# A change to a kernel

A Trainium2 kernel in raw Bass. Each change is traced through the code before it is run; then its result is given, and at the end why.

## The inputs

From the reference program:

~~~python
D_MODEL = 1024
BATCH = 1
SEQ = 2048
DEPTH = 1
CHUNK = 64
D_MIX = D_MODEL
HEAD_DIM = 64
D_ATTN = D_MIX // 2
N_Q_HEADS = D_ATTN // HEAD_DIM
N_KV_HEADS = 2
Q_PER_KV = N_Q_HEADS // N_KV_HEADS
WINDOW = 128
WINDOW_CHUNKS = WINDOW // CHUNK
ROPE_THETA = 500000.0
ROPE_DIM = HEAD_DIM // 4
D_CONV = D_MIX - D_ATTN
CONV_WIDTH = 31
D_FF = 2816
FFN_CONV_WIDTH = 3
LN_EPS = 1e-5
ALPHA = (2.0 * DEPTH) ** 0.25
BETA = (8.0 * DEPTH) ** -0.25
Q_END = N_Q_HEADS * HEAD_DIM
K_END = Q_END + N_KV_HEADS * HEAD_DIM
V_END = K_END + N_KV_HEADS * HEAD_DIM
D_IN = V_END + 2 * D_CONV
MAX_POS_OFFSET = 100000
kernel_name = "hymba_conformer_swa_sink_convffn_deepnorm"
_drawn_inputs = setup_inputs
def setup_inputs(seed: int = 0) -> dict:
    key = jax.random.key(seed)
    ks = jax.random.split(key, 20)
    f32 = jnp.float32
    L = DEPTH
    def nrm(k, shape, scale):
        return jax.random.normal(k, shape, f32) * scale
    x = jax.random.normal(ks[0], (BATCH, SEQ, D_MODEL), f32)
    offsets = jax.random.randint(ks[1], (BATCH, 1), 0, MAX_POS_OFFSET, dtype=jnp.int32)
    positions = offsets + jnp.arange(SEQ, dtype=jnp.int32)[None, :]
    in_ln_g = 1.0 + nrm(ks[2], (D_MODEL,), 0.02)
    in_ln_b = nrm(ks[3], (D_MODEL,), 0.02)
    col_scale = jnp.concatenate([jnp.ones((K_END,), f32),
                                 jnp.full((V_END - K_END,), BETA, f32),
                                 jnp.ones((D_IN - V_END,), f32)])
    w_in = nrm(ks[4], (L, D_MODEL, D_IN), D_MODEL ** -0.5) * col_scale
    sinks = nrm(ks[5], (L, N_Q_HEADS), 0.5)
    conv_w = nrm(ks[6], (L, CONV_WIDTH, D_CONV), CONV_WIDTH ** -0.5)
    conv_b = nrm(ks[7], (L, D_CONV), 0.02)
    conv_ln_g = 1.0 + nrm(ks[8], (L, D_CONV), 0.02)
    conv_ln_b = nrm(ks[9], (L, D_CONV), 0.02)
    w_o = nrm(ks[10], (L, D_MIX, D_MODEL), BETA * D_MIX ** -0.5)
    ln1_g = 1.0 + nrm(ks[11], (L, D_MODEL), 0.02)
    ln1_b = nrm(ks[12], (L, D_MODEL), 0.02)
    w_up = nrm(ks[13], (L, D_MODEL, 2 * D_FF), D_MODEL ** -0.5)
    ffn_conv_w = nrm(ks[14], (L, FFN_CONV_WIDTH, 2 * D_FF), FFN_CONV_WIDTH ** -0.5)
    ffn_conv_b = nrm(ks[15], (L, 2 * D_FF), 0.02)
    w_down = nrm(ks[16], (L, D_FF, D_MODEL), BETA * D_FF ** -0.5)
    ln2_g = 1.0 + nrm(ks[17], (L, D_MODEL), 0.02)
    ln2_b = nrm(ks[18], (L, D_MODEL), 0.02)
    return {"x": x, "positions": positions, "in_ln_g": in_ln_g, "in_ln_b": in_ln_b,
            "w_in": w_in, "sinks": sinks, "conv_w": conv_w, "conv_b": conv_b,
            "conv_ln_g": conv_ln_g, "conv_ln_b": conv_ln_b, "w_o": w_o,
            "ln1_g": ln1_g, "ln1_b": ln1_b, "w_up": w_up, "ffn_conv_w": ffn_conv_w,
            "ffn_conv_b": ffn_conv_b, "w_down": w_down, "ln2_g": ln2_g, "ln2_b": ln2_b}
def setup_inputs(seed=0):
    import zlib
    import numpy as np
    out = dict(_drawn_inputs(seed))
    spreads = {}
    factors = {'in_ln_b': 2.818,
     'sinks': 64.0,
     'conv_b': 6.649,
     'conv_ln_g': 8.0,
     'conv_ln_b': 21.428,
     'ln1_g': 2.698,
     'ln1_b': 2.759,
     'ffn_conv_b': 6.421,
     'ln2_g': 8.2,
     'ln2_b': 8.342}
    for name, (base, spread) in spreads.items():
        noise = np.random.default_rng([zlib.crc32(name.encode()), seed]).standard_normal(out[name].shape)
        drawn = base * np.exp(spread * noise) if base else spread * noise
        out[name] = __import__('jax').numpy.asarray(drawn.astype(out[name].dtype))
    for name, factor in factors.items():
        out[name] = (out[name] * factor).astype(out[name].dtype)
    return out
~~~

## The kernel

This version passes the check below. Parts that the changes do not touch are left out, as marked.

~~~python
from contextlib import ExitStack
import numpy as np
import concourse.bass as bass
from concourse import mybir
F32 = mybir.dt.float32
F32R = mybir.dt.float32r
I32 = mybir.dt.int32
ALU = mybir.AluOpType
ACT = mybir.ActivationFunctionType
AX = mybir.AxisListType
P = 128
SEQ = 2048
D = 1024
# ... lines 14 to 22 left out
FTAPS = 3
EPS = 1e-5
ROT = HEAD // 4
# ... lines 26 to 28 left out
NT = SEQ // P
BLK = 512
NB = SEQ // BLK
RB = BLK // P
CT = DC // P
QT = QKV // P
FT = DFF // P
# ... lines 36 to 57 left out
class Count:
    def __init__(self, sem, eng):
        self.sem, self.eng, self.base, self.n = sem, eng, 0, 0
    def inc(self, ins):
        ins.then_inc(self.sem, 1)
        self.n += 1
        return self.n
    def wait(self, n=None):
        self.eng.wait_ge(self.sem, self.base + (self.n if n is None else n))
def row_to_all(ap):
    return ap.rearrange("(o n) -> o n", o=1).broadcast_to([P, ap.shape[0]])
def refine_rstd(nc, chain, rstd, v, y, t):
    chain.wait()
    chain.inc(nc.vector.tensor_tensor(t, y, y, ALU.mult))
    chain.wait()
    chain.inc(nc.vector.scalar_tensor_tensor(out=t, in0=t, scalar=-0.5, in1=v, op0=ALU.mult, op1=ALU.mult))
    chain.wait()
    chain.inc(nc.vector.scalar_tensor_tensor(out=rstd, in0=t, scalar=1.5, in1=y, op0=ALU.add, op1=ALU.mult))
def phase_project(nc, x, positions, ln_g, ln_b, w_tiles, par, con, h_scr, qkv_scr, conv_scr, trig_scr):
    ctx = ExitStack()
    with ctx:
        def sb(name, shape, dt=F32):
            return ctx.enter_context(nc.sbuf_tensor(name, shape, dt))
        used = []
        def sem(name):
            used.append(ctx.enter_context(nc.semaphore(name)))
            return used[-1]
# ... lines 85 to 98 left out
        g_bc, b_bc = gb[:, 0, :], gb[:, 1, :]
# ... lines 100 to 103 left out
        stat = sb("a_stat", [P, RB, 2, 6])
        mv = sb("a_mv", [P, RB, 2])
        vs = sb("a_vs", [P, 5, RB])
        veps, root, inv, tmp, rstd = (vs[:, k, :] for k in range(5))
# ... lines 108 to 120 left out
        norm_ok, scaled_ok, h_ok = sem("a_norm"), sem("a_scaled"), sem("a_h")
# ... lines 122 to 135 left out
        def _(sp):
# ... lines 137 to 148 left out
            def store(n, r):
                sp.wait_ge(h_ok, RB * n + (r + 1))
                sp.dma_start(h_scr[bass.ds(RB * n + r, 1), :, :].rearrange("o p d -> p (o d)"), hs[r]).then_inc(h_st[r], 16)
# ... lines 152 to 166 left out
        def _(act):
# ... lines 168 to 173 left out
            def norm(n, r):
                act.wait_ge(nmr_ok, n + 1)
                if not (isinstance(n, int) and n == 0):
                    act.wait_ge(h_st[r], n * 16)
                nc.scalar.activation(hs[r], xs[:, r, :], ACT.Identity, bias=nmr[:, r:r + 1],
                                     scale=rstd[:, r:r + 1]).then_inc(norm_ok, 1)
# ... lines 180 to 288 left out
        def _(pool):
            nc.gpsimd.memset(half_pi[:], float(np.pi / 2)).then_inc(half_pi_ok, 1)
            nc.gpsimd.memset(glu[:, 0, 0:HALO], 0.0).then_inc(glu_ok, 1)
            def weights_lo(s, slot):
                pool.wait_ge(whi_ok, s + 1)
                nc.gpsimd.tensor_tensor(w_lo[:, slot, :, :], w_raw[:, slot, :, :], w_hi[:, slot, :, :].bitcast(F32),
                                        ALU.subtract).then_inc(wlo_ok, 1)
            def add_bias(n, r):
                pool.wait_ge(scaled_ok, RB * n + (r + 1))
                nc.gpsimd.tensor_tensor(hs[r], hs[r], b_bc, ALU.add).then_inc(h_ok, 1)
            def gate(e, slot, col):
                pool.wait_ge(mm_free, e + 3)
                v = glu[:, slot, bass.ds(col, BLK)]
                nc.gpsimd.tensor_tensor(v, v, sig[:], ALU.mult).then_inc(glu_ok, 1)
# ... lines 303 to 323 left out
            pool.wait_ge(tp_ok, NT)
            nc.gpsimd.memset(glu[:, 1, 0:HALO], 0.0).then_inc(pad_ok, 1)
            def tap_sums(j, at):
                for i in range(at * ACT_TAPS // 2, (at + 1) * ACT_TAPS // 2):
# ... lines 328 to 334 left out
                    nc.gpsimd.tensor_tensor(p, p, prod[:, i % 2, :], ALU.add).then_inc(part_ok, 1)
# ... lines 336 to 347 left out
        def _(dve):
# ... lines 349 to 355 left out
            def block_stats(n):
                chain.wait()
# ... lines 358 to 360 left out
                chain.wait()
                nc.vector.tensor_scalar(veps, mv[:, :, 1], EPS, None, ALU.add).then_inc(veps_ok, 1)
# ... lines 363 to 366 left out
                chain.wait()
                nc.vector.scalar_tensor_tensor(out=nmr[:], in0=mv[:, :, 0], scalar=-1.0, in1=rstd, op0=ALU.mult,
                                               op1=ALU.mult).then_inc(nmr_ok, 1)
                assert chain.n == STEPS
            def scale(n, r):
                dve.wait_ge(norm_ok, RB * n + (r + 1))
                nc.vector.tensor_tensor(hs[r], hs[r], g_bc, ALU.mult).then_inc(scaled_ok, 1)
            def lo_of(n, r):
                dve.wait_ge(hi_ok, RB * n + (r + 1))
                at = bass.ds((RB * n + r) * P, P)
                nc.vector.tensor_tensor(hT_lo[:, :, at], tp[r % 2], hT_hi[:, :, at].bitcast(F32), ALU.subtract).then_inc(lo_ok, 1)
# ... lines 378 to 404 left out
            seq = Count(ang_seq, dve)
            dve.wait_ge(pos_ld, 16 * (ROT // 2 + 1))
            seq.inc(nc.vector.tensor_copy(ang[:], pos[:]))
            seq.wait()
            seq.inc(nc.vector.tensor_scalar(ang[:], ang[:], freq[:, 0:1], None, ALU.mult))
            seq.wait()
            seq.inc(nc.vector.tensor_scalar(turns[:], ang[:], 1 / TWO_PI, ROUND, ALU.mult, ALU.add))
            seq.wait()
            seq.inc(nc.vector.tensor_scalar(turns[:], turns[:], ROUND, None, ALU.subtract))
            for pi_k in (PI_1, PI_2, PI_3):
                seq.wait()
                seq.inc(nc.vector.scalar_tensor_tensor(out=ang[:], in0=turns[:], scalar=-pi_k, in1=ang[:], op0=ALU.mult, op1=ALU.add))
            seq.wait()
            nc.vector.tensor_scalar(ang[:], ang[:], BELOW_PI, -BELOW_PI, ALU.min, ALU.max).then_inc(ang_ok, 1)
            dve.wait_ge(ang_ok, 1)
            nc.vector.scalar_tensor_tensor(out=turns[:], in0=ang[:], scalar=-1.0, in1=ang[:], op0=ALU.mult, op1=ALU.max).then_inc(ang_ok, 1)
            dve.wait_ge(pad_ok, 1)
            with dve.Fori(0, CT) as j:
# ... lines 423 to 425 left out
                for k in range(ACT_TAPS, TAPS):
# ... lines 427 to 429 left out
                    else:
                        chain.wait()
# ... lines 432 to 434 left out
                chain.wait()
                dve.wait_ge(part_ok, (ACT_TAPS - 1) * NB * (j + 1) + 2)
                dve.wait_ge(conv_free, 16 * (j + 1))
                nc.vector.tensor_tensor(conv_out[:, bass.ds(j % 2, 1), :].rearrange("p o t -> p (o t)"), acc[:], part,
                                        ALU.add).then_inc(conv_ok, 1)
        @block.tensor
        def _(pe):
# ... lines 442 to 470 left out
            pe.wait_ge(lo_ok, NT)
# ... lines 472 to 503 left out
def phase_mix(nc, trig_scr, par, con, w_o, ln_g, ln_b, h_scr, qkv_scr, conv_scr, h1_scr, h1T_scr):
    ctx = ExitStack()
    with ctx:
        def sb(name, shape, dt=F32):
            return ctx.enter_context(nc.sbuf_tensor(name, shape, dt))
        def ps(name, shape):
            return ctx.enter_context(nc.psum_tensor(name, shape, F32))
        def sem(name):
            return ctx.enter_context(nc.semaphore(name))
# ... lines 513 to 520 left out
        g_bc, b_bc = sb("m_g", [P, D]), sb("m_b", [P, D])
# ... lines 522 to 539 left out
        stat, mv = sb("m_stat", [P, 2, 6]), sb("m_mv", [P, 2])
        lv, ly, lt, lr = (sb(f"m_l{k}", [P, 1]) for k in range(4))
# ... lines 542 to 545 left out
        mean = var = aux[:, 0:P]
        vT = tps[:, BLK:BLK + 2 * P].rearrange("p (c k) -> p c k", c=CHUNKS)
        pv = score[0][:, :, :].rearrange("p g k -> p (g k)").rearrange("p (c t q) -> p c t q", c=CHUNKS, t=4)
        con_ld, trig_ld, row_ld = sem("m_con_ld"), sem("m_trig_ld"), sem("m_row_ld")
# ... lines 550 to 564 left out
        resid_ok, lv_ok, ly_ok, norm_ok, scaled_ok, h1_ok, h1T_ok = (sem("m_" + n) for n in ("resid", "lv", "ly", "norm", "scaled", "h1", "h1T"))
        soft_seq, cn_seq, ln_seq, z_seq, lact_seq, cact_seq, stats_seen = (sem("m_" + n) for n in ("soft_seq", "cn_seq", "ln_seq", "z_seq", "lact_seq", "cact_seq", "stats_seen"))
# ... lines 567 to 577 left out
        def _(sp):
            def load_in(x):
# ... lines 580 to 587 left out
                half = ROT // 2
                for g in range(NKV):
                    row = HEAD * g
                    heads = q_rows[4 * HEAD * g:4 * HEAD * (g + 1), x.tokens()].rearrange("(h d) t -> d h t", d=HEAD)
                    for to, of in ((0, half), (half, 0)):
                        sp.dma_start(turned[row + to:row + to + half, x.slot, 0:4, :], heads[of:of + half]).then_inc(turned_ld[x.slot], 16)
                        sp.dma_start(turned[row + to:row + to + half, x.slot, 4, :], qkv_scr[4, row + of:row + of + half, x.tokens()]).then_inc(turned_ld[x.slot], 16)
# ... lines 595 to 626 left out
            sp.dma_start(g_bc[:], row_to_all(ln_g)).then_inc(row_ld, 16)
            sp.dma_start(b_bc[:], row_to_all(ln_b)).then_inc(row_ld, 16)
# ... lines 629 to 637 left out
        def _(pool):
# ... lines 639 to 641 left out
            nc.gpsimd.memset(eps[:], EPS).then_inc(pads_ok, 1)
# ... lines 643 to 647 left out
            def rotate(n):
# ... lines 649 to 651 left out
                nc.gpsimd.tensor_tensor(qk_cos[:, :, :], qk_in[:, n.slot, :, :], each(cos[:, tok], 5), ALU.mult).then_inc(cos_ok, 1)
# ... lines 653 to 656 left out
                nc.gpsimd.tensor_tensor(kr[:, CHUNK:], qk_cos[:, 4, :], qk_sin[:, 4, :], ALU.add).then_inc(kr_ok, 1)
                pool.wait_ge(sin_qk_ok, 2 * n.t + 2)
                view = "p t (c q) -> p c t q"
                nc.gpsimd.tensor_tensor(qr[:, :, :].rearrange("p c (t q) -> p c t q", t=4),
                                        qk_cos[:, 0:4, :].rearrange(view, c=CHUNKS),
                                        qk_sin[:, 0:4, :].rearrange(view, c=CHUNKS), ALU.add).then_inc(qr_ok, 1)
            def affine(p):
                pool.wait_ge(norm_ok, p.t + 1)
                nc.gpsimd.tensor_tensor(r[:, p.slot, :], r[:, p.slot, :], g_bc[:], ALU.mult).then_inc(scaled_ok, 1)
                pool.wait_ge(scaled_ok, p.t + 1)
                nc.gpsimd.tensor_tensor(r[:, p.slot, :], r[:, p.slot, :], b_bc[:], ALU.add).then_inc(h1_ok, 1)
# ... lines 668 to 673 left out
            def first(n):
                rotate(n)
                for k in WO_POOL:
                    pool.wait_ge(wo_hi_ok, k + 1)
                    nc.gpsimd.tensor_tensor(wo_lo[:, k, :], wo_raw[:, k % WO_SLOTS, :], wo_hi[:, k, :].bitcast(F32),
                                            ALU.subtract).then_inc(wo_lo_pool_ok, 1)
                pool.wait_ge(row_ld, 32)
            steps(pool, first, step, lambda p, c: affine(p), affine)
        @block.scalar
        def _(act):
# ... lines 684 to 693 left out
            def square(n):
                act.wait_ge(centre_ok, n.t + 1)
                nc.scalar.activation(squares[:, :, :], cc[:, :, :], ACT.Square).then_inc(square_ok, 1)
# ... lines 697 to 699 left out
            def conv_root(n):
                act.wait_ge(var_ps, n.t + 1)
                nc.scalar.activation(cln[:], var, ACT.Ln, bias=eps[:]).then_inc(cact_seq, 1)
# ... lines 703 to 723 left out
            def row_root(p):
                act.wait_ge(lv_ok, p.t + 1)
                nc.scalar.activation(lt[:], lv[:], ACT.Ln).then_inc(lact_seq, 1)
                act.wait_ge(lact_seq, p.t + 1)
                nc.scalar.activation(ly[:], lt[:], ACT.Exp, scale=-0.5).then_inc(ly_ok, 1)
# ... lines 729 to 732 left out
            def store(p):
                act.wait_ge(h1_ok, p.t + 1)
                act.dma_start(h1_scr[bass.ds(p.t, 1), :, :].rearrange("o p d -> p (o d)"), r[:, p.slot, :]).then_inc(h1_st[p.slot], 16)
                act.wait_ge(h1T_ok, p.t + 2)
                act.dma_start(h1T_scr[:, :, p.tokens()].rearrange("k p t -> p k t"), h1T[:, p.slot, :, :]).then_inc(h1T_st[p.slot], 16)
# ... lines 738 to 765 left out
            def final(p):
# ... lines 767 to 769 left out
                for s in range(2):
                    act.wait_ge(h1_st[s], 16 * (NT // 2 + 1))
                    act.wait_ge(h1T_st[s], 16 * (NT // 2 + 1))
# ... lines 773 to 777 left out
        def _(dve):
            nc.vector.memset(cos[:], 1.0).then_inc(cos_pad, 1)
            dve.wait_ge(trig_ld, 16 * 8)
            for g in range(NKV):
                nc.vector.tensor_scalar(sin[HEAD * g:HEAD * g + ROT // 2, :], sin[HEAD * g:HEAD * g + ROT // 2, :], -1.0, None, ALU.mult).then_inc(minus_ok, 1)
            dve.wait_ge(minus_ok, NKV)
            dve.wait_ge(con_ld, 16 * 5)
            def wo_lo_of(ks):
                for k in ks:
                    dve.wait_ge(wo_hi_ok, k + 1)
                    nc.vector.tensor_tensor(wo_lo[:, k, :], wo_raw[:, k % WO_SLOTS, :], wo_hi[:, k, :].bitcast(F32),
                                            ALU.subtract).then_inc(wo_lo_ok, 1)
            def residual(p):
# ... lines 791 to 794 left out
                nc.vector.scalar_tensor_tensor(out=r[:, p.slot, :], in0=h_in[:, p.slot, :], scalar=ALPHA, in1=y[:],
                                               op0=ALU.mult, op1=ALU.add).then_inc(resid_ok, 1)
            def attn_lo(c):
                dve.wait_ge(attn_hi_ok, c.t + 1)
                view = "p t (c q) -> p c t q"
                nc.vector.tensor_tensor(mix_lo[:, c.slot, 0:4, :].rearrange(view, c=CHUNKS), pv,
                                        mix_hi[:, c.slot, 0:4, :].bitcast(F32).rearrange(view, c=CHUNKS),
                                        ALU.subtract).then_inc(attn_lo_ok, 1)
            def rotate(n):
# ... lines 804 to 806 left out
                nc.vector.tensor_tensor(qk_sin[:, 4, :], turned[:, n.slot, 4, :], sin[:, tok], ALU.mult).then_inc(sin_qk_ok, 1)
                nc.vector.tensor_tensor(qk_sin[:, 0:4, :], turned[:, n.slot, 0:4, :], each(sin[:, tok], 4), ALU.mult).then_inc(sin_qk_ok, 1)
            def centre(n):
                dve.wait_ge(mean_ps, n.t + 1)
                after(dve, cact_seq, 4 * n.t - 2)
                nc.vector.tensor_tensor(cc[:, :, :], conv_in[:, n.slot, :, :], each(mean, CT), ALU.subtract).then_inc(centre_ok, 1)
            def row_stats(p):
                seq = Count(ln_seq, dve)
# ... lines 815 to 818 left out
                seq.wait()
                dve.sem_inc(stats_seen, 1)
                seq.inc(nc.vector.bn_aggr(mv[:], stat[:].rearrange("p a s -> p (a s)")))
                seq.wait()
                nc.vector.tensor_scalar(lv[:], mv[:, 1:2], EPS, None, ALU.add).then_inc(lv_ok, 1)
            def row_norm(p):
                seq = Count(ln_seq, dve)
# ... lines 826 to 828 left out
                seq.wait()
                nc.vector.tensor_scalar(r[:, p.slot, :], r[:, p.slot, :], mv[:, 0:1], lr[:], ALU.subtract, ALU.mult).then_inc(norm_ok, 1)
# ... lines 831 to 833 left out
            def soft_shift(n, g):
# ... lines 835 to 844 left out
                nc.vector.tensor_tensor(prob[:, g, :, KEYS], sink[:, g, :], peak[:, g, :], ALU.subtract).then_inc(soft_seq, 1)
                nc.vector.scalar_tensor_tensor(out=prob[:, g, :, 0:KEYS], in0=score[g][:, :, :], scalar=SCALE,
                                               in1=along(peak[:, g, :], KEYS), op0=ALU.mult, op1=ALU.subtract).then_inc(shift_ok, 1)
            def soft_norm(n, g):
                dve.wait_ge(exp_ok, NKV * n.t + (g + 1))
                nc.vector.tensor_reduce(den[:, g, :], prob[:, g, :, :], AX.X, ALU.add).then_inc(soft_seq, 1)
                dve.wait_ge(soft_seq, n.t * (NKV * 5) + (3 * NKV + 2 * g + 1))
                nc.vector.reciprocal(inv[:, g, :], den[:, g, :]).then_inc(soft_seq, 1)
                dve.wait_ge(soft_seq, n.t * (NKV * 5) + (3 * NKV + 2 * g + 2))
                nc.vector.tensor_tensor(prob[:, g, :, 0:KEYS], prob[:, g, :, 0:KEYS], along(inv[:, g, :], KEYS), ALU.mult).then_inc(prob_ok, 1)
# ... lines 855 to 858 left out
            def conv_norm(n):
                seq = Count(cn_seq, dve)
# ... lines 861 to 864 left out
                seq.wait()
                assert seq.n == 4
                nc.vector.tensor_tensor(cc[:, :, :], cc[:, :, :], each(cr[:], CT), ALU.mult).then_inc(cn_ok, 1)
            def log_gate(n):
                dve.wait_ge(gate_ok, n.t + 1)
                nc.vector.scalar_tensor_tensor(out=ce[:, :, :], in0=cz[:, :, :], scalar=0.0, in1=ce[:, :, :],
                                               op0=ALU.min, op1=ALU.subtract).then_inc(z_seq, 1)
            def swish(n):
                dve.wait_ge(gate_exp_ok, n.t + 1)
                after(dve, conv_lo_ok, n.t)
                nc.vector.tensor_tensor(sw[:, :, :], cz[:, :, :], ce[:, :, :], ALU.mult).then_inc(swish_ok, 1)
            def conv_lo(n):
                dve.wait_ge(conv_hi_ok, n.t + 1)
                nc.vector.tensor_tensor(mix_lo[:, n.slot, 4:8, :], sw[:, :, :], mix_hi[:, n.slot, 4:8, :].bitcast(F32),
                                        ALU.subtract).then_inc(conv_lo_ok, 1)
# ... lines 880 to 918 left out
        def _(pe):
# ... lines 920 to 950 left out
            def project(c, ks):
                for k in ks:
# ... lines 953 to 962 left out
                    for a, w in ((mix_hi, wo_hi), (mix_hi, wo_lo), (mix_lo, wo_hi)):
                        for half in range(2):
                            at = slice(half * BLK, (half + 1) * BLK)
                            m = nc.tensor.matmul(y[:, at], a[:, c.slot, k, :], w[:, k, at],
                                                 start=(k == 0 and w is wo_hi and a is mix_hi),
                                                 stop=(k == KT - 1 and a is mix_lo))
# ... lines 969 to 988 left out
            def step(p, c, n):
                means(n)
                if c is not None:
# ... lines 992 to 994 left out
                if c is not None:
# ... lines 996 to 999 left out
                if c is not None:
                    project(c, (7,))
                values(n)
                if p is not None:
                    h1_transposes(p, NKV * (p.t + 3))
            def last(p, c):
                project(c, range(KT))
                h1_transposes(p, NKV * NT)
# ... lines 1008 to 1014 left out
P1, P5, P6, P4, P7, P2, P3 = range(7)
def phase_up(nc, par, w_tiles, h1T_scr, act_scr):
    ctx = ExitStack()
    with ctx:
        def sb(name, shape, dt=F32):
            return ctx.enter_context(nc.sbuf_tensor(name, shape, dt))
        def sem(name):
            return ctx.enter_context(nc.semaphore(name))
# ... lines 1023 to 1034 left out
        bias = sb("u_bias", [P, 2 * FT])
        mm = [[ctx.enter_context(nc.psum_tensor(f"u_mm{m}{n}", [P, BLK], F32)) for n in range(NB)] for m in range(2)]
# ... lines 1037 to 1046 left out
        block = ctx.enter_context(nc.Block())
# ... lines 1048 to 1056 left out
        def _(sp):
            for q in range(2 * NB):
# ... lines 1059 to 1064 left out
                if q == 1:
                    sp.dma_start(taps[:, :, :], par[:, PAR_FTAPS:PAR_FB].rearrange("p (c t) -> p c t", t=FTAPS)).then_inc(par_ld, 16)
                    sp.dma_start(bias[:], par[:, PAR_FB:PAR_SINK]).then_inc(par_ld, 16)
# ... lines 1068 to 1071 left out
            def store_even(e):
# ... lines 1073 to 1075 left out
                sp.dma_start(to(P7, e), s34[:]).then_inc(s3_st, 16)
            def store_odd(e):
                sp.wait_ge(act_ok, 2 * e + 2)
                sp.dma_start(wide(to(P2, e)), half_of(y[:, 1, :], 0)).then_inc(odd_st, 16)
# ... lines 1080 to 1085 left out
                sp.dma_start(to(P3, e), s34[:]).then_inc(s4_st, 16)
# ... lines 1087 to 1094 left out
            for b in range(2):
                at = slice(b * BLK, (b + 1) * BLK)
                for h, ph in ((0, P2), (1, P4)):
# ... lines 1098 to 1100 left out
                for ph, src, ok, st in ((P5, s1, s1_ok, s1_st), (P6, s2, s2_ok, s2_st), (P3, s34, s4_ok, s4_st)):
# ... lines 1102 to 1109 left out
        def _(pool):
# ... lines 1111 to 1113 left out
            def difference(e):
                pool.wait_ge(act_ok, 2 * e + 1)
                pool.wait_ge(s4_st, 16 * e + 16)
                nc.gpsimd.tensor_tensor(wide(s34[:]), half_of(even[:], 0), half_of(even[:], 1), ALU.subtract).then_inc(s3_ok, 1)
            def sums(e):
                pool.wait_ge(act_ok, 2 * e + 2)
                pool.wait_ge(s1_st, 16 * e + 16)
                nc.gpsimd.tensor_tensor(wide(s1[:]), half_of(even[:], 1), half_of(y[:, 1, :], 1), ALU.add).then_inc(s1_ok, 1)
                pool.wait_ge(s1_ok, e + 1)
                pool.wait_ge(s2_st, 16 * e + 16)
                nc.gpsimd.tensor_tensor(wide(s2[:]), wide(s1[:]), half_of(even[:], 0), ALU.subtract).then_inc(s2_ok, 1)
                pool.wait_ge(s2_ok, e + 1)
                pool.wait_ge(s3_st, 16 * e + 16)
                nc.gpsimd.tensor_tensor(wide(s34[:]), half_of(y[:, 1, :], 0), wide(s2[:]), ALU.subtract).then_inc(s4_ok, 1)
            def last_sums(b):
# ... lines 1129 to 1136 left out
                nc.gpsimd.tensor_tensor(s1[:, at], even[:, hi], y[:, 1, hi], ALU.add).then_inc(s1_ok, 1)
                pool.wait_ge(s1_ok, e + 1 + b)
                nc.gpsimd.tensor_tensor(s2[:, at], s1[:, at], even[:, lo], ALU.subtract).then_inc(s2_ok, 1)
                pool.wait_ge(s2_ok, e + 1 + b)
                nc.gpsimd.tensor_tensor(s34[:, at], y[:, 1, lo], s2[:, at], ALU.subtract).then_inc(s4_ok, 1)
# ... lines 1142 to 1148 left out
        def _(act):
# ... lines 1150 to 1152 left out
            def take(count, m, n):
                act.wait_ge(mm_ok, count + 1)
                nc.scalar.copy(z[:, m, bass.ds(PAD + n * BLK, BLK)], mm[m][n][:]).then_inc(z_ok, 1)
# ... lines 1156 to 1159 left out
            for q in range(2 * NB):
# ... lines 1161 to 1165 left out
                if q % 2 and q > 1:
                    for m in range(2):
                        take(q - 3 + m, m, q // 2 - 1)
            for m in range(2):
                take(2 * NB - 2 + m, m, NB - 1)
                weights_hi(2, m)
            gelu(0)
            def pair(j, last):
                act.wait_ge(conv_ok, 2 * j - 1)
                for n in range(NB):
                    take(products_count(j, 0, n), 0, n)
# ... lines 1177 to 1179 left out
                for n in range(NB):
                    take(products_count(j, 1, n), 1, n)
# ... lines 1182 to 1189 left out
        def _(dve):
            def weights_lo(s, slot):
                dve.wait_ge(whi_ok, s + 1)
                nc.vector.tensor_tensor(w_lo[:, slot, :, :], w_raw[:, slot, :, :], w_hi[:, slot, :, :].bitcast(F32),
                                        ALU.subtract).then_inc(wlo_ok, 1)
            def tap(s, k):
                return taps[:, bass.ds(s, 1), k:k + 1].rearrange("p o t -> p (o t)")
            def convolve(j, m):
                s, steps = 2 * j + m, FTAPS - 1
                dve.wait_ge(z_ok, NB * s + NB)
                nc.vector.tensor_scalar(y[:, m, :], z[:, m, PAD:], tap(s, PAD), bias[:, bass.ds(s, 1)], ALU.mult,
                                        ALU.add).then_inc(conv_seq, 1)
                for k in range(PAD):
                    dve.wait_ge(conv_seq, steps * s + (k + 1))
                    v = nc.vector.scalar_tensor_tensor(out=y[:, m, :], in0=z[:, m, k:k + SEQ], scalar=tap(s, k),
                                                       in1=y[:, m, :], op0=ALU.mult, op1=ALU.add)
                    v.then_inc(conv_seq if k < PAD - 1 else conv_ok, 1)
            def last_value():
                s, base = 2 * FT - 1, (FTAPS - 1) * (2 * FT - 1)
                for n in range(NB):
                    at = slice(n * BLK, (n + 1) * BLK)
                    dve.wait_ge(z_ok, NB * s + n + 1)
                    nc.vector.tensor_scalar(y[:, 1, at], z[:, 1, PAD + n * BLK:PAD + (n + 1) * BLK], tap(s, PAD),
                                            bias[:, s:s + 1], ALU.mult, ALU.add).then_inc(conv_seq, 1)
                    for k in range(PAD):
                        dve.wait_ge(conv_seq, base + (PAD + 1) * n + (k + 1))
                        nc.vector.scalar_tensor_tensor(out=y[:, 1, at], in0=z[:, 1, n * BLK + k:(n + 1) * BLK + k], scalar=tap(s, k),
                                                       in1=y[:, 1, at], op0=ALU.mult, op1=ALU.add).then_inc(conv_seq, 1)
                    dve.wait_ge(conv_seq, base + (PAD + 1) * (n + 1))
                    dve.wait_ge(gelu_ok, FT)
                    nc.vector.tensor_tensor(y[:, 1, at], y[:, 1, at], y[:, 0, at], ALU.mult).then_inc(last_ok, 1)
            def gated(j, out):
                dve.wait_ge(gelu_ok, j + 1)
                dve.wait_ge(conv_ok, 2 * j + 2)
                nc.vector.tensor_tensor(out, y[:, 1, :], y[:, 0, :], ALU.mult).then_inc(act_ok, 1)
            for q in range(2 * NB):
# ... lines 1226 to 1229 left out
                nc.vector.tensor_tensor(hT_lo[:, at, bass.ts(q // 2, BLK)], stage[:, q % 2, :, :],
                                        hT_hi[:, at, bass.ts(q // 2, BLK)].bitcast(F32), ALU.subtract).then_inc(lo_ok, 1)
# ... lines 1232 to 1264 left out
        def _(pe):
            def products(m, n, ks=range(KT)):
                for k in ks:
                    for w, h in ((w_hi, hT_hi), (w_hi, hT_lo), (w_lo, hT_hi)):
                        last = nc.tensor.matmul(mm[m][n][:], w[:, m, k, :], h[:, k, bass.ts(n, BLK)],
                                                start=(k == 0 and w is w_hi and h is hT_hi),
                                                stop=(k == KT - 1 and w is w_lo))
# ... lines 1272 to 1288 left out
def phase_down(nc, w_down, ln_g, ln_b, act_scr, h1_scr, out):
    ctx = ExitStack()
    with ctx:
        def sb(name, shape, dt=F32):
            return ctx.enter_context(nc.sbuf_tensor(name, shape, dt))
        def sem(name):
            return ctx.enter_context(nc.semaphore(name))
        RAW = 5
        PAIRS = NT // 2
        UNITS = 7 * PAIRS
        BANKS = 4
        wd_hi = sb("d_wd_hi", [P, 2, HALF, BLK], F32R)
        wd_lo = sb("d_wd_lo", [P, 2, HALF, BLK], F32R)
        wd_raw = sb("d_wd_raw", [P, RAW, BLK])
        total = sb("d_total", [P, 2, PAIRS, D])
        a_raw = sb("d_a_raw", [P, 2, HALF, P])
        a_hi = sb("d_a_hi", [P, 2, HALF, P], F32R)
# ... lines 1306 to 1314 stand in the diff
        wsum_ok, wfin_ok, whi_ok, wlo_ok = sem("d_wsum"), sem("d_wfin"), sem("d_whi"), sem("d_wlo")
        ahi_ok, alo_ok, y_ok = sem("d_ahi"), sem("d_alo"), sem("d_y_ok")
# ... lines 1317 to 1323 stand in the diff
        def rows(half, i):
            t = (2 * (i // RB) + half) * RB + i % RB
            return slice(t * P, (t + 1) * P)
        def tile_of(half, i):
            return 2 * (i // RB) * RB + half * RB + i % RB
        PIECES = {P1: [(0, 0)], P5: [(0, 1)], P6: [(1, 1)], P4: [(1, 0)], P7: [(1, 1), (0, 1)], P2: [(1, 0)], P3: [(1, 1)]}
        FIRST_PIECE = [HALF * (ph + (ph > P7)) for ph in range(7)]
        def piece(ph, k, which=0):
# ... lines 1332 to 1346 stand in the diff
                ph, i = divmod(u, PAIRS)
                if u > 1:
                    sp.wait_ge(alo_ok, u - 1)
                sp.dma_start(a_raw[:, u % 2, :, :], act_scr[ph, :, :, i * P:(i + 1) * P].rearrange("k p t -> p k t")).then_inc(a_ld[u % 2], 16)
            def load_w(ph, k):
                for which, (odd, half) in enumerate(PIECES[ph]):
                    q = piece(ph, k, which)
                    if q >= RAW:
                        sp.wait_ge(wlo_ok, OWNER[q - RAW] + 1)
                    sp.dma_start(wd_raw[:, q % RAW, :], w_down[2 * k + odd, :, half * BLK:(half + 1) * BLK]).then_inc(wd_ld[q % RAW], 16)
            def load_h1(i, cols, free):
                if free is not None:
                    sp.wait_ge(*free)
                for half in (LO, HI):
                    sp.dma_start(h1[:, half, :], h1_scr[tile_of(half, i), :, cols]).then_inc(h1_ld, 16)
            load_w(P1, 0)
            load_a(0)
            for k in range(1, HALF):
# ... lines 1365 to 1372 stand in the diff
                    load_a(u + 2)
                if ph < P3:
                    for k in SHARE[i]:
# ... lines 1376 to 1383 stand in the diff
                n = HALF * (ph - 1) + k
                q = piece(ph, k)
                t = wd_raw[:, q % RAW, :]
                pool.wait_ge(wd_ld[q % RAW], 16 * (q // RAW + 1))
                if ph == P7:
                    r = piece(ph, k, 1)
                    pool.wait_ge(wd_ld[r % RAW], 16 * (r // RAW + 1))
                    nc.gpsimd.tensor_tensor(t, t, wd_raw[:, r % RAW, :], ALU.subtract).then_inc(wfin_ok, 1)
                    return
                old = (ph - 1) % 2
                pool.wait_ge(wlo_ok, HALF * (ph - 1) + k + 1)
# ... lines 1395 to 1413 stand in the diff
                act.wait_ge(a_ld[u % 2], 16 * (u // 2 + 1))
                if u > 1:
                    act.wait_ge(y_ok, u - 1)
                nc.scalar.copy(a_hi[:, u % 2, :, :], a_raw[:, u % 2, :, :]).then_inc(ahi_ok, 1)
            def weights_hi(ph, k):
                q = piece(ph, k)
                if ph in (P5, P6, P4, P7):
                    act.wait_ge(wfin_ok, HALF * (ph - 1) + k + 1)
                else:
                    act.wait_ge(wd_ld[q % RAW], 16 * (q // RAW + 1))
                if ph > 1:
                    act.wait_ge(y_ok, PAIRS * (ph - 1))
                nc.scalar.copy(wd_hi[:, ph % 2, k, :], wd_raw[:, q % RAW, :]).then_inc(whi_ok, 1)
            def take(u):
                ph, i = divmod(u, PAIRS)
                if ph == P1:
                    act.wait_ge(y_ok, u + 1)
                    nc.scalar.copy(total[:, LO, i, FIRST], y[u % BANKS][:]).then_inc(p1_ok, 1)
# ... lines 1432 to 1437 stand in the diff
            def store(n):
                half, i = LN_ORDER[n]
                act.wait_ge(out_ok, n + 1)
                act.dma_start(out[0, rows(half, i), :], total[:, half, i, :]).then_inc(out_st, 16)
            nc.scalar.preload_act_table(ACT.Sqrt)
            weights_hi(P1, 0)
# ... lines 1444 to 1471 stand in the diff
            def act_lo(u):
                dve.wait_ge(ahi_ok, u + 1)
                nc.vector.tensor_tensor(a_lo[:, u % 2, :, :], a_raw[:, u % 2, :, :], a_hi[:, u % 2, :, :].bitcast(F32),
                                        ALU.subtract).then_inc(alo_ok, 1)
            def weights_lo(ph, k):
                dve.wait_ge(whi_ok, HALF * ph + k + 1)
                nc.vector.tensor_tensor(wd_lo[:, ph % 2, k, :], wd_raw[:, piece(ph, k) % RAW, :],
                                        wd_hi[:, ph % 2, k, :].bitcast(F32), ALU.subtract).then_inc(wlo_ok, 1)
            def take(u):
                ph, i = divmod(u, PAIRS)
                q11, q12 = total[:, LO, i, FIRST], total[:, LO, i, SECOND]
                q21, q22 = total[:, HI, i, FIRST], total[:, HI, i, SECOND]
                ps = y[u % BANKS][:]
                if ph in (P1, P5):
                    return
                dve.wait_ge(y_ok, u + 1)
                if ph == P6:
                    dve.wait_ge(p1_ok, i + 1)
                    nc.vector.tensor_tensor(q21, q11, ps, ALU.add).then_inc(u2_ok, 1)
                    dve.wait_ge(u2_ok, i + 1)
                    dve.wait_ge(p5_ok, i + 1)
                    nc.vector.tensor_tensor(q12, q21, q22, ALU.add).then_inc(u2p5_ok, 1)
                elif ph == P4:
                    dve.wait_ge(u2p5_ok, i + 1)
                    nc.vector.tensor_tensor(q21, q21, ps, ALU.add).then_inc(p4_ok, 1)
                    dve.wait_ge(p4_ok, i + 1)
                    dve.wait_ge(h1_ld, 32 * (i + 1))
                    nc.vector.scalar_tensor_tensor(out=total[:, :, i, FIRST], in0=h1[:], scalar=ALPHA, in1=total[:, :, i, FIRST],
                                                   op0=ALU.mult, op1=ALU.add).then_inc(left_ok, 1)
                elif ph == P7:
# ... lines 1502 to 1561 stand in the diff
                ph, i = divmod(u, PAIRS)
                done = {P1: p1_ok, P5: p5_ok, P6: u2_ok, P4: p4_ok, P7: c22_ok, P2: c11_ok, P3: c12_ok}[ph]
                pe.wait_ge(done, i + 1)
            for u in range(UNITS):
                ph, i = divmod(u, PAIRS)
                pe.wait_ge(alo_ok, u + 1)
                if u >= BANKS:
                    bank_free(u - BANKS)
                for k in range(HALF):
                    if i == 0:
                        pe.wait_ge(wlo_ok, HALF * ph + k + 1)
                    for a, w in ((a_hi, wd_hi), (a_hi, wd_lo), (a_lo, wd_hi)):
                        m = nc.tensor.matmul(y[u % BANKS][:], a[:, u % 2, k, :], w[:, ph % 2, k, :],
                                             start=(k == 0 and a is a_hi and w is wd_hi),
                                             stop=(k == HALF - 1 and a is a_lo))
                m.then_inc(y_ok, 1)
def build(nc, io, out):
    def scratch(name, shape):
        return nc.dram_tensor(name, shape, F32, kind="Internal").ap()
    h, h1 = scratch("h_scr", (NT, P, D)), scratch("h1_scr", (NT, P, D))
# ... lines 1582 to 1588 left out
def lay_out(v):
# ... lines 1590 to 1602 left out
    assert par.shape == (P, PAR_N)
    w_o = a["w_o"][0]
    heads = w_o[:DC].reshape(2, NQ // 2, HEAD, D).transpose(1, 0, 2, 3).reshape(NQ // 2, P, D)
    con = np.zeros((P, CON_N), np.float32)
    con[:, CON_ID:CON_ID + P] = np.eye(P)
    for base in (0, HEAD):
        for i in range(ROT // 2):
            con[base + ROT // 2 + i, CON_ROT + base + i] = -1.0
            con[base + i, CON_ROT + base + ROT // 2 + i] = 1.0
    con[:, CON_FREQ] = np.repeat(ROPE_THETA ** (-np.arange(ROT // 2) / (ROT // 2)), NT)
    con[:, CON_ONES:CON_ONES + P] = 1 / DC
    return {
        "x": a["x"][0], "positions": a["positions"], "in_ln_g": a["in_ln_g"], "in_ln_b": a["in_ln_b"],
        "w_in": columns(a["w_in"][0], IN_TILES), "w_o": np.ascontiguousarray(
            np.concatenate([heads, w_o[DC:].reshape(CT, P, D)]).transpose(1, 0, 2)),
        "w_up": columns(a["w_up"][0], ffn_order), "w_down": a["w_down"][0].reshape(FT, P, D),
# ... lines 1619 to 1621 left out
def kernel(**inputs):
# ... lines 1623 to 1627 left out
    out = nc.dram_tensor("out", (1, SEQ, D), F32, kind="ExternalOutput").ap()
# ... lines 1629 to 1631 left out
~~~

## The check

Each version is built for the chip and then run in the instruction-level simulator with its race detector on. The run must end, and the outputs must be finite and agree with the reference within bounds. A version can fail by a data race, a semaphore race, a deadlock, NaN or inf, wrong values, a read of memory that it has not written, or a refusal by the build. The simulator fills memory that was never written with NaN and refuses most reads of bytes that still belong to an earlier tile.

## Change 1, to the kernel above

~~~diff
--- before.py
+++ after.py
@@ -1306,9 +1306,11 @@
         a_lo = sb("d_a_lo", [P, 2, HALF, P], F32R)
         h1 = sb("d_h1", [P, 2, BLK])
         g_bc, b_bc = sb("d_g", [P, D]), sb("d_b", [P, D])
-        stat, mv = sb("d_stat", [P, 2, 6]), sb("d_mv", [P, 2])
-        lv, ls, ly, lt, lr = (sb(f"d_l{k}", [P, 1]) for k in range(5))
+        row_sum, minus_mean, squares_sum = (sb("d_" + n, [P, 1]) for n in ("row_sum", "minus_mean", "squares_sum"))
+        lv, ls, ly, lt = (sb(f"d_l{k}", [P, 1]) for k in range(4))
+        lr = sb("d_lr", [P, 2])
         y = [ctx.enter_context(nc.psum_tensor(f"d_y{s}", [P, BLK], F32)) for s in range(BANKS)]
+        unused = ctx.enter_context(nc.psum_tensor("d_unused", [P, D], F32))
         wd_ld = [sem(f"d_wd_ld{s}") for s in range(RAW)]
         a_ld = [sem(f"d_a_ld{s}") for s in range(2)]
         h1_ld, row_ld, out_st = sem("d_h1_ld"), sem("d_row_ld"), sem("d_out_st")
@@ -1317,7 +1319,7 @@
         p1_ok, p5_ok, u2_ok, u2p5_ok, p4_ok = sem("d_p1"), sem("d_p5"), sem("d_u2"), sem("d_u2p5"), sem("d_p4")
         left_ok, right_ok = sem("d_left"), sem("d_right")
         c21_ok, c22_ok, c11_ok, c12_ok = sem("d_c21"), sem("d_c22"), sem("d_c11"), sem("d_c12")
-        ln_seq, lv_ok, ls_ok, norm_ok, scaled_ok, out_ok = (sem("d_" + n) for n in ("ln_seq", "lv", "ls", "norm", "scaled", "out"))
+        ln_seq, sum_ok, mean_ok, ssq_ok, lv_ok, ls_ok, gain_ok, out_ok = (sem("d_" + n) for n in ("ln_seq", "sum", "mean", "ssq", "lv", "ls", "gain", "out"))
         block = ctx.enter_context(nc.Block())
         LO, HI = 0, 1
         FIRST, SECOND = slice(0, BLK), slice(BLK, D)
@@ -1332,15 +1334,10 @@
             return FIRST_PIECE[ph] + len(PIECES[ph]) * k + which
         OWNER = [HALF * ph + k for ph in range(7) for k in range(HALF) for _ in PIECES[ph]]
         SHARE = ((0, 1), (2, 3), (4, 5), (6, 7), (8,), (9,), (10,), ())
-        NORM_HI = {(P2, 2): 0, (P2, 4): 1, (P2, 5): 2, (P2, 6): 3, (P2, 7): 4, (P3, 0): 5, (P3, 2): 6, (P3, 4): 7}
-        LN_ORDER = []
-        for ph in (P2, P3):
-            for i in range(PAIRS):
-                if (ph, i) in NORM_HI:
-                    LN_ORDER.append((HI, NORM_HI[ph, i]))
-                if ph == P3 and i:
-                    LN_ORDER.append((LO, i - 1))
-        LN_ORDER.append((LO, PAIRS - 1))
+        LN_ORDER = [(HI, i) for i in range(PAIRS)] + [(LO, i) for i in range(PAIRS)]
+        def norm_at(u):
+            n = u - PAIRS * P2 - 1
+            return n if 0 <= n else None
         @block.sync
         def _(sp):
             def load_a(u):
@@ -1365,8 +1362,6 @@
                 load_w(P1, k)
                 if k == 4:
                     load_a(1)
-            sp.dma_start(g_bc[:], row_to_all(ln_g)).then_inc(row_ld, 16)
-            sp.dma_start(b_bc[:], row_to_all(ln_b)).then_inc(row_ld, 16)
             for u in range(UNITS):
                 ph, i = divmod(u, PAIRS)
                 if u + 2 < UNITS:
@@ -1376,8 +1371,11 @@
                         load_w(ph + 1, k)
                 if ph == P4:
                     load_h1(i, FIRST, (left_ok, i) if i else None)
-                if ph == P2:
+                if ph == P7:
                     load_h1(i, SECOND, (right_ok, i) if i else (left_ok, PAIRS))
+                if u == PAIRS * P7:
+                    sp.dma_start(g_bc[:], row_to_all(ln_g)).then_inc(row_ld, 16)
+                    sp.dma_start(b_bc[:], row_to_all(ln_b)).then_inc(row_ld, 16)
         @block.gpsimd
         def _(pool):
             def weight_sum(ph, k):
@@ -1395,19 +1393,9 @@
                 nc.gpsimd.tensor_tensor(t, t, wd_hi[:, old, k, :].bitcast(F32), ALU.subtract).then_inc(wsum_ok, 1)
                 pool.wait_ge(wsum_ok, n + 1)
                 nc.gpsimd.tensor_tensor(t, t, wd_lo[:, old, k, :].bitcast(F32), ALU.subtract).then_inc(wfin_ok, 1)
-            def affine(n):
-                half, i = LN_ORDER[n]
-                r = total[:, half, i, :]
-                pool.wait_ge(norm_ok, n + 1)
-                nc.gpsimd.tensor_tensor(r, r, g_bc[:], ALU.mult).then_inc(scaled_ok, 1)
-                pool.wait_ge(scaled_ok, n + 1)
-                nc.gpsimd.tensor_tensor(r, r, b_bc[:], ALU.add).then_inc(out_ok, 1)
             for ph in (P5, P6, P4, P7):
                 for k in range(HALF):
                     weight_sum(ph, k)
-            pool.wait_ge(row_ld, 32)
-            for n in range(NT):
-                affine(n)
         @block.scalar
         def _(act):
             def act_hi(u):
@@ -1432,6 +1420,25 @@
                 if ph == P5:
                     act.wait_ge(y_ok, u + 1)
                     nc.scalar.copy(total[:, HI, i, SECOND], y[u % BANKS][:]).then_inc(p5_ok, 1)
+            def row_of(n):
+                half, i = LN_ORDER[n]
+                return total[:, half, i, :]
+            def row_sums(n):
+                half, i = LN_ORDER[n]
+                act.wait_ge(right_ok if half == HI else c12_ok, i + 1)
+                if half == HI:
+                    act.wait_ge(c21_ok, i + 1)
+                else:
+                    act.wait_ge(c11_ok, i + 1)
+                if n:
+                    act.wait_ge(mean_ok, n)
+                nc.scalar.activation(unused[:], row_of(n), ACT.Identity, accum_out=row_sum[:]).then_inc(sum_ok, 1)
+            def row_squares(n):
+                act.wait_ge(mean_ok, n + 1)
+                if n:
+                    act.wait_ge(lv_ok, n)
+                act.wait_ge(sum_ok, n + 1)
+                nc.scalar.activation(unused[:], row_of(n), ACT.Square, bias=minus_mean[:], accum_out=squares_sum[:]).then_inc(ssq_ok, 1)
             def root(n):
                 act.wait_ge(lv_ok, n + 1)
                 nc.scalar.activation(ls[:], lv[:], ACT.Sqrt).then_inc(ls_ok, 1)
@@ -1444,28 +1451,28 @@
             act_hi(0)
             for k in range(1, HALF):
                 weights_hi(P1, k)
-            n = 0
             for u in range(UNITS):
                 ph, i = divmod(u, PAIRS)
+                n = norm_at(u)
                 if u + 1 < UNITS:
                     act_hi(u + 1)
                 if u:
                     take(u - 1)
+                if n is not None:
+                    row_sums(n)
+                    row_squares(n)
                 if ph < P3:
                     for k in SHARE[i]:
                         weights_hi(ph + 1, k)
-                if (ph, i) in NORM_HI:
+                if n is not None:
                     root(n)
-                    if n:
-                        store(n - 1)
-                    n += 1
-                if ph == P3 and i:
-                    root(n)
-                    store(n - 1)
-                    n += 1
-            root(n)
-            store(n - 1)
-            store(n)
+                if n is not None and n > 1:
+                    store(n - 2)
+            row_sums(NT - 1)
+            row_squares(NT - 1)
+            root(NT - 1)
+            for n in range(NT - 2, NT):
+                store(n)
             act.wait_ge(out_st, 16 * NT)
         @block.vector
         def _(dve):
@@ -1502,60 +1509,69 @@
                     dve.wait_ge(left_ok, i + 1)
                     nc.vector.tensor_tensor(q21, q21, ps, ALU.add).then_inc(c21_ok, 1)
                     nc.vector.tensor_tensor(q22, q12, ps, ALU.add).then_inc(c22_ok, 1)
-                elif ph == P2:
-                    nc.vector.tensor_tensor(q11, q11, ps, ALU.add).then_inc(c11_ok, 1)
                     dve.wait_ge(c22_ok, i + 1)
                     dve.wait_ge(h1_ld, 32 * (PAIRS + i + 1))
                     nc.vector.scalar_tensor_tensor(out=total[:, :, i, SECOND], in0=h1[:], scalar=ALPHA, in1=total[:, :, i, SECOND],
                                                    op0=ALU.mult, op1=ALU.add).then_inc(right_ok, 1)
+                elif ph == P2:
+                    nc.vector.tensor_tensor(q11, q11, ps, ALU.add).then_inc(c11_ok, 1)
                 else:
                     dve.wait_ge(right_ok, i + 1)
                     nc.vector.tensor_tensor(q12, q12, ps, ALU.add).then_inc(c12_ok, 1)
-            def norm(n):
+            def row_mean(n):
+                dve.wait_ge(sum_ok, n + 1)
+                if n:
+                    dve.wait_ge(ssq_ok, n)
+                nc.vector.tensor_scalar(minus_mean[:], row_sum[:], -1.0 / D, None, ALU.mult).then_inc(mean_ok, 1)
+            def row_rstd(n):
+                seq = Count(ln_seq, dve)
+                seq.base = n * 4
+                dve.wait_ge(ssq_ok, n + 1)
+                nc.vector.tensor_scalar(lv[:], squares_sum[:], 1.0 / D, EPS, ALU.mult, ALU.add).then_inc(lv_ok, 1)
+                dve.wait_ge(ls_ok, n + 1)
+                seq.inc(nc.vector.reciprocal(ly[:], ls[:]))
+                refine_rstd(nc, seq, lr[:, n % 2:n % 2 + 1], lv[:], ly[:], lt[:])
+                seq.wait()
+                assert seq.n == 4
+            def row_gain(n):
                 half, i = LN_ORDER[n]
                 r = total[:, half, i, :]
-                seq = Count(ln_seq, dve)
-                seq.base = n * 7
-                if half == HI:
-                    dve.wait_ge(c21_ok, i + 1)
-                    dve.wait_ge(right_ok, i + 1)
-                else:
-                    dve.wait_ge(c11_ok, i + 1)
-                    dve.wait_ge(c12_ok, i + 1)
-                for a in range(2):
-                    seq.inc(nc.vector.bn_stats(stat[:, a, :], r[:, a * BLK:(a + 1) * BLK]))
-                seq.wait()
-                seq.inc(nc.vector.bn_aggr(mv[:], stat[:].rearrange("p a s -> p (a s)")))
-                seq.wait()
-                nc.vector.tensor_scalar(lv[:], mv[:, 1:2], EPS, None, ALU.add).then_inc(lv_ok, 1)
-                dve.wait_ge(ls_ok, n + 1)
-                seq.inc(nc.vector.reciprocal(ly[:], ls[:]))
-                refine_rstd(nc, seq, lr[:], lv[:], ly[:], lt[:])
-                seq.wait()
-                assert seq.n == 7
-                nc.vector.tensor_scalar(r, r, mv[:, 0:1], lr[:], ALU.subtract, ALU.mult).then_inc(norm_ok, 1)
+                nc.vector.scalar_tensor_tensor(out=r, in0=r, scalar=minus_mean[:], in1=g_bc[:], op0=ALU.add, op1=ALU.mult).then_inc(gain_ok, 1)
+            def row_out(n):
+                half, i = LN_ORDER[n]
+                r = total[:, half, i, :]
+                dve.wait_ge(gain_ok, n + 1)
+                nc.vector.scalar_tensor_tensor(out=r, in0=r, scalar=lr[:, n % 2:n % 2 + 1], in1=b_bc[:], op0=ALU.mult, op1=ALU.add).then_inc(out_ok, 1)
             for k in range(HALF):
                 weights_lo(P1, k)
                 if k == 0:
                     act_lo(0)
-            n = 0
             for u in range(UNITS):
                 ph, i = divmod(u, PAIRS)
+                n = norm_at(u)
+                if u:
+                    take(u - 1)
+                if n is not None:
+                    if n:
+                        row_out(n - 1)
+                    else:
+                        dve.wait_ge(row_ld, 32)
+                    row_mean(n)
                 if u + 1 < UNITS:
                     act_lo(u + 1)
-                if u:
-                    take(u - 1)
                 if ph < P3:
                     for k in SHARE[i]:
                         weights_lo(ph + 1, k)
-                if (ph, i) in NORM_HI:
-                    norm(n)
-                    n += 1
-                if ph == P3 and i:
-                    norm(n)
-                    n += 1
+                if n is not None:
+                    row_rstd(n)
+                    dve.wait_ge(ssq_ok, n + 1)
+                    row_gain(n)
             take(UNITS - 1)
-            norm(n)
+            row_out(NT - 2)
+            row_mean(NT - 1)
+            row_rstd(NT - 1)
+            row_gain(NT - 1)
+            row_out(NT - 1)
         @block.tensor
         def _(pe):
             def bank_free(u):
~~~

### Trace

1. The diff, hunk by hunk.
- Buffers: `stat`, `mv` go; `row_sum`, `minus_mean`, `squares_sum` [P,1] and two-column `lr` come; new PSUM `unused` [P, D].
- Semaphores: `norm_ok`, `scaled_ok` go; `sum_ok`, `mean_ok`, `ssq_ok`, `gain_ok` come.
- Schedule: `NORM_HI` goes; `LN_ORDER` is HI 0..7 then LO 0..7; `norm_at(u)` is new.
- SP: `g_bc`, `b_bc` loads move to u = 32; the second `h1` load moves from P2 to P7.
- Pool: `affine` is removed with its `row_ld`, `norm_ok` and `scaled_ok` waits.
- Activation queue: `row_sums` and `row_squares` are added; `root` and `store` are rescheduled.
- Vector: `right_ok` moves to P7; the normalisation is split into `row_mean`, `row_rstd`, `row_gain`, `row_out`; `take` now precedes `act_lo`.

2. Constants. NT = 2048/128 = 16, PAIRS = 8, UNITS = 56. From `P1, P5, P6, P4, P7, P2, P3 = range(7)`, P7 = 4, P2 = 5, P3 = 6. `norm_at(u)` gives u - 41 when that is not negative: u = 41 gives 0, u = 48 gives 7, u = 49 gives 8, u = 55 gives 14. Row 15 is left to the code after the loop.

3. Space. PSUM holds four `y` banks of 512 fp32 plus `unused` at 1024 fp32, two banks: six of eight. SBUF changes by a few dozen bytes per partition. The Trainium skill allows ScalarE writes of 4-byte dtypes into PSUM with a free size up to 4K; `unused` is fp32 with 1024 elements. Nothing here speaks for a refusal.

4. Is a row complete when `row_sums` reads it? HI row i needs `c21_ok` and `right_ok` at i+1, both from P7 (units 32..39), and both are waited for. `right_ok` waits `c22_ok` before rewriting SECOND. LO row i needs `c11_ok` and `c12_ok`, both waited for. Row 8 (LO 0) at u = 49 depends on take(48), which Vector issues at the top of its u = 49 trip. P3 waits `right_ok` before changing q12. The data order closes.

5. Can the moved `h1` load block? At SP trip 32 it waits `left_ok` 8, raised in take(31) on Vector's trip 32. At trip 33 it waits `right_ok` 1, raised by take(32) on Vector's trip 33, which needs `h1_ld` 32*9, supplied by SP's trip 32. Before it, `load_w(P2, k)` reuses raw slots: P2 starts at piece 66, so k = 5 at trip 34 waits on the owner of piece 66, P2 k = 0, done on Vector's trip 32. `load_a(u + 2)` waits `alo_ok` u+1, done on Vector's trip u-1. No cycle appears.

6. Does placing `take(u - 1)` before `act_lo(u + 1)` block PE? `take` can wait for `y_ok` u. `act_lo(u + 1)` needs `ahi_ok` u+2, whose `act_hi` already waits `y_ok` u. PE's unit u needs only `alo_ok` u+1 from trip u-1. Nothing new is delayed in a cycle.

7. The two-engine exchange, n = 0 at u = 41. Activation raises `sum_ok` to 1; Vector's `row_mean(0)` waits for that and raises `mean_ok`; `row_squares(0)` follows and raises `ssq_ok`. Activation then issues `weights_hi`, and Vector `act_lo` and `weights_lo`, before `row_rstd` raises `lv_ok` and `root` answers with `ls_ok`. The order of the two queues agrees. Middle trip n = 7: `row_sums(7)` waits `mean_ok` 7, raised at n = 6.

8. Reuse of small buffers.
- `minus_mean` is rewritten after `ssq_ok` n, and after `row_out(n-1)` waited `gain_ok` n, so both readers are done.
- `squares_sum` is rewritten after `lv_ok` n.
- `unused`: `row_squares` waits `sum_ok`; the next `row_sums` comes behind `root(n)`, whose `lv_ok` follows `ssq_ok`.
- `row_gain` writes the row only after `ssq_ok` n+1, so Activation has finished reading it.
- `lr` column n%2: its last reader `row_out(n-2)` precedes `row_gain(n-1)` on Vector's strict FIFO, and `gain_ok` n is waited before column reuse in `row_rstd(n)`.
- `ln_seq` takes four increments per row, matching `seq.base = n * 4`.
- `g_bc` and `b_bc` are loaded at u = 32, and Vector waits `row_ld` 32 before n = 0, which replaces Pool's removed wait.

9. Does every row reach DRAM? In the loop: `if n is not None and n > 1: store(n - 2)`. The trips n = 2..14 give store(0) .. store(12), thirteen stores. After the loop: `for n in range(NT - 2, NT): store(n)`, which is store(14) and store(15). Row 13 is in neither set: its loop trip would be n = 15, and `norm_at` ends at 14 with u = 55.

10. What does the missing store do? `store` is the only place that increments `out_st`: `act.dma_start(out[0, rows(half, i), :], total[:, half, i, :]).then_inc(out_st, 16)`. Thirteen plus two is fifteen calls, so `out_st` ends at 15 * 16 = 240. The Activation queue then executes `act.wait_ge(out_st, 16 * NT)`, that is 256. The whole phase is printed, and no other increment of `out_st` exists. The wait can never be met, on any schedule.

11. Do the tail stores get that far? store(14) waits `out_ok` 15 and store(15) waits `out_ok` 16. Vector runs `row_out(14)` after take(55), then `row_mean(15)`, `row_rstd(15)`, `row_gain(15)`, `row_out(15)`, so `out_ok` reaches 16. Activation matches with `row_sums(15)`, `row_squares(15)`, `root(15)`. Both stores go out, and the queue stops at the last wait.

12. Weighing. The exchanges of steps 4 to 8 show no unordered access, no cycle and no illegal operand. The certain fault is the count in steps 9 and 10: LN_ORDER[13], which is LO row 5, is never stored, so the final wait asks for 256 and gets 240. The unwritten rows of `out` would also be bad, but the run would not end to let them be compared. The forecast is a hang on the Activation queue at the end of the phase.

Verdict before the run: it deadlocks (chance of passing: 2 in 100).

### Result

The version deadlocked.

~~~text
DeadlockException: Deadlock detected!
simulate(): machine quiescent with 5 timeline(s) still parked — deadlock:
  The program has branches, so an instruction said to be still to come may never run.
  Core 0: ACT is stuck at I-9218 (UnconditionalBranch, just after kernel.py:1448): d_out_st (Sem250) is 240 and must be >= 256. Everything found on this core that adds to it has run; ACT I-6432 (DMACopy, kernel.py:1448) is the last in program order.
  Core 0: SP is stuck at I-9228 (EventSemaphore, just after kernel.py:1347): barrier_Pool_Activation_PE_DVE_SP_release (Sem97) is 0 and must be >= 1. PL I-9231 (EventSemaphore) would add 4, but comes 1 instruction after I-9230, where PL is stuck.
  Core 0: DVE is stuck at I-9226 (EventSemaphore, just after kernel.py:1544): barrier_Pool_Activation_PE_DVE_SP_release (Sem97) is 0 and must be >= 1. PL I-9231 (EventSemaphore) would add 4, but comes 1 instruction after I-9230, where PL is stuck.
  Core 0: PL is stuck at I-9230 (EventSemaphore, just after kernel.py:1389): barrier_Pool_Activation_PE_DVE_SP_gather (Sem96) is 3 and must be >= 4. ACT I-9221 (Drain, just after kernel.py:1448) would add 1, but comes 1 instruction after I-9218, where ACT is stuck.
  Core 0: PE is stuck at I-9224 (EventSemaphore, just after kernel.py:1590): barrier_Pool_Activation_PE_DVE_SP_release (Sem97) is 0 and must be >= 1. PL I-9231 (EventSemaphore) would add 4, but comes 1 instruction after I-9230, where PL is stuck.
~~~

## Trying a fix

Steps 9 and 10 found this fault. ACT is stuck with d_out_st (Sem250) at 240, needing 256: one store short, row 13. SP, DVE, PL and PE only park at the closing barrier behind ACT. The tail range must start at NT - 3, since the loop ends at store(12).

~~~diff
--- before.py
+++ after.py
@@ -1472,5 +1472,5 @@
             row_squares(NT - 1)
             root(NT - 1)
-            for n in range(NT - 2, NT):
+            for n in range(NT - 3, NT):
                 store(n)
             act.wait_ge(out_st, 16 * NT)
~~~

The loop issues store(0) to store(12) and the tail now issues 13, 14 and 15, so 16 stores bring out_st to 256. store(13) waits for out_ok 14, which row_out(13) raises at u = 54, so no new wait can block. The failed run already reached the end of every queue. The remaining risk is a comparison or a race that the deadlock hid; the small buffers, the lr columns and the row sums all look ordered. Chance of passing: 93 in 100.

The patched version passed the check.

The run confirms that 16 stores satisfy the final wait and that values and ordering pass; the patched version was not run on a chip. The patch cures the fault and gives up nothing of the change. Two slips in the forecast: "raises at u = 54" should be u = 55, where n = 14 calls `row_out(13)`; and "reached the end of every queue" is false, since ACT stopped at its last wait.

## Why change 1 failed

A wait on a total needs every increment that the total counts, so the loop and the tail together must store each row once. Before the change, `store(n - 1)` lagged one row behind: the loop issued rows 0 to 13, and the tail's `store(n - 1)` and `store(n)` issued 14 and 15. The change widened the lag to two rows but kept a tail of two.

A chip would be harmed too, by the code's arithmetic (not run): the wait cannot be met on any schedule, and the Trainium skill's page on debugging hangs lists an unsatisfiable semaphore wait as a cause of a hang.

The trace in hindsight. The forecast before the run of change 1 was right. Steps 9 and 10 decided it, and they hold. Step 11 holds as well: both tail stores went out, since the reported count already includes them. Step 6 says too much with "needs only `alo_ok` u+1": PE also waits for `wlo_ok` where `i == 0`, and for `bank_free(u - BANKS)` from u = 4 on. Vector and Activation feed those waits on earlier trips, so its conclusion stands.

Recounted: P7 = 4 and P2 = 5; `norm_at` 0 at u = 41 and 14 at u = 55; six PSUM banks of eight; P2's first piece 66 = 11 * 6, reusing slots five pieces later; four `ln_seq` increments per row.

The result settles step 7's exchange and step 5's loads as free of a cycle, because all fifteen issued stores completed. The patched version passed, so the run showed no second fault behind the deadlock.

To carry over. When a change delays a per-row call inside a loop, list the indices the loop issues and those the tail issues, check that together they cover every row once, and compare their increments with the constant in the final wait.
